# A change to a kernel

A Trainium2 kernel in raw Bass. Each change is traced through the code before it is run; then its result is given, and at the end why.

## The inputs

From the reference program:

~~~python
D_MODEL = 1024
BATCH = 1
SEQ = 512
DEPTH = 2
GRID_W = 64
D_MIX = D_MODEL
ATTN_WIDTH = D_MIX // 2
SSD_WIDTH = D_MIX - ATTN_WIDTH
HEAD_DIM = 64
N_Q_HEADS = ATTN_WIDTH // HEAD_DIM
N_KV_HEADS = 2
KV_WIDTH = N_KV_HEADS * HEAD_DIM
Q_BLOCK = 128
ROPE_THETA = 10000.0
ROPE_AXIS_DIM = HEAD_DIM // 2
SSD_HEAD_DIM = 64
SSD_HEADS = SSD_WIDTH // SSD_HEAD_DIM
SSD_GROUPS = 2
D_STATE = 128
D_CONV = 5
CONV_PAD = D_CONV // 2
CHUNK = 128
CONV_CH = SSD_WIDTH + 2 * SSD_GROUPS * D_STATE
DT_MIN = 0.001
DT_MAX = 0.1
D_IN_PROJ = ATTN_WIDTH + 2 * KV_WIDTH + SSD_WIDTH + CONV_CH + 2 * SSD_HEADS
D_FF = -(-8 * D_MODEL // (3 * 256)) * 256
EPS = 1e-6
SWA_Q_HEADS = 8
SWA_KV_HEADS = 2
WINDOW = 128
BLOCK = 128
DIFF_HEADS = 4
DIFF_QK_DIM = 64
DIFF_V_DIM = 2 * DIFF_QK_DIM
D_FF_2 = ((8 * D_MODEL // 3 + 127) // 128) * 128
CONV_WIDTH = 3
NEG = -1e30
SWA_Q = SWA_Q_HEADS * HEAD_DIM
SWA_KV = SWA_KV_HEADS * HEAD_DIM
DIFF_Q = DIFF_HEADS * 2 * DIFF_QK_DIM
def setup_inputs(seed=0):
    out = dict(first_inputs(seed))
    for name, value in second_inputs(seed + 1).items():
        if name != "x":
            out[name + "_2"] = value
    return out
def setup_inputs(seed=0):
    import zlib
    import numpy as np
    out = dict(_drawn_inputs(seed))
    spreads = {}
    factors = {'q_norm_w': 8.0,
     'k_norm_w': 8.0,
     'norm_ffn_w': 2.749,
     'g_attn_2': 2.987,
     'qn_a_2': 8.0,
     'kn_a_2': 8.0,
     'sink_2': 8.0,
     'qn_b_2': 7.747,
     'kn_b_2': 8.0,
     'lk2_2': 4.905,
     'subln_2': 3.865,
     'g_ffn_2': 3.123,
     'conv_b_2': 4.474}
    for name, (base, spread) in spreads.items():
        noise = np.random.default_rng([zlib.crc32(name.encode()), seed]).standard_normal(out[name].shape)
        drawn = base * np.exp(spread * noise) if base else spread * noise
        out[name] = __import__('jax').numpy.asarray(drawn.astype(out[name].dtype))
    for name, factor in factors.items():
        out[name] = (out[name] * factor).astype(out[name].dtype)
    return out
~~~

## The kernel

This version passes the check below. Parts that the changes do not touch are left out, as marked.

~~~python
from contextlib import ExitStack
import numpy as np
import concourse.bass as bass
from concourse import mybir
F32 = mybir.dt.float32
F32R = mybir.dt.float32r
BF16 = mybir.dt.bfloat16
ALU = mybir.AluOpType
ACT = mybir.ActivationFunctionType
AX = mybir.AxisListType
P = 128
D_MODEL, SEQ, LAYERS = 1024, 512, 2
KT = D_MODEL // P
TB = SEQ // P
HD = 64
# ... lines 16 to 18 left out
COLS = 256
GW = KT * COLS
QUARTERS = D_MODEL // COLS
IN_A, IN_B = 10, 9
# ... lines 23 to 52 left out
def build(nc, weights, params_a, params_b, consts, x_in, x_out):
    with ExitStack() as ctx:
# ... lines 55 to 82 left out
        neg_max = sb("neg_max", [P, 32])
# ... lines 84 to 97 left out
        h_mix_hi, h_mix_lo = mix["h_mix_hi"], mix["h_mix_lo"]
# ... lines 99 to 126 left out
        with ExitStack() as stage:
            B = overlay(stage, "space_b_early",
# ... lines 129 to 134 left out
            for n, shape, dt in (("b_va", [P, TB, 128], F32), ("b_vb", [P, TB, 512], F32),
                                 ("b_kd_hi", [P, 2, SEQ], F32R), ("b_kd_lo", [P, 2, SEQ], F32R)):
                B[n] = stage.enter_context(nc.sbuf_tensor(n, shape, dt))
# ... lines 138 to 151 left out
        banks = ctx.enter_context(nc.psum_tensor("bank", [P, 8, 512], F32))
        bank = [banks[:, j, :] for j in range(8)]
        def both_banks(pair, width):
            return banks[:, pair[0]:pair[1] + 1, 0:width]
# ... lines 156 to 183 left out
        t_done = sem("t_done")
        t_hi_done = sem("t_hi_done")
        t_free = sem("t_free")
        s_done, max_done, e_done, pt_done, o_done = (
            sem(n) for n in ("s_done", "max_done", "e_done", "pt_done", "o_done"))
# ... lines 189 to 192 left out
        ds_done, dmax_done, de_done, dw_done, dpt_done, dptc, do_done, do_free = (
            sem(n) for n in ("ds_done", "dmax_done", "de_done", "dw_done", "dpt_done", "dptc", "do_done", "do_free"))
# ... lines 195 to 207 left out
        d_done, sc_done, dec_ready, ym_done, yi_done, y_taken = (
            sem(n) for n in ("d_done", "sc_done", "dec_ready", "ym_done", "yi_done", "y_taken"))
# ... lines 210 to 261 left out
        def _(act):
# ... lines 263 to 268 left out
            def split_half(g, part):
                s = g % 2
                act.wait_ge(w_in[s], 16 * (g // 2))
                act.wait_ge(bank_done, 2 * (g - 2) + 2)
                cols = slice(part * GW // 2, (part + 1) * GW // 2)
                nc.scalar.activation(w_hi[s][:, cols], w_raw[s][:, cols], ACT.Copy)
                if part == 1:
                    act.drain().then_inc(w_hi_done, 1)
# ... lines 277 to 343 left out
            def tile_hi(count, base, dst, scale=None):
                act.wait_ge(t_done, base + count + 1)
                kw = {} if scale is None else {"scale": scale}
                nc.scalar.activation(dst, bank[turn_bank(base, count)][:, :], ACT.Identity, **kw).then_inc(t_hi_done, 1)
            def pair_exp(lay, i, par_, width, probs):
                act.wait_ge(max_done, 32 * lay + 2 * i + par_ + 1)
                if i >= 2:
                    act.wait_ge(pt_done, 32 * lay + 2 * (i - 2) + par_ + 1)
                c = 2 * i + par_
                nc.scalar.activation(probs[i % 2][par_][:, 0:width], bank[S_BANKS[i % 2][par_]][:, 0:width], ACT.Exp,
                                     bias=neg_max[:, c:c + 1], accum_out=denom[:, c:c + 1]).then_inc(e_done, 1)
            def pair_copy(lay, u, width, pts):
                act.wait_ge(pt_done, 32 * lay + 2 * u + 1)
                if u >= 2:
                    act.wait_ge(o_done, 32 * lay + 2 * (u - 2) + 2)
                nc.scalar.activation(pts[u % 2][0][:, 0:width], bank[PT_BANKS[0]][:, 0:width], ACT.Copy).then_inc(ptc[0], 1)
            def factors_copy(lay, t, r_sb):
                act.wait_ge(r_done, 4 * lay + t + 1)
                nc.scalar.activation(r_sb[:, :], bank[3][:, :], ACT.Copy).then_inc(r_taken, 1)
            def out_hi(lay, t, on, hi):
                act.wait_ge(o_free, 4 * lay + t + 1)
                nc.scalar.activation(hi[:, :, t * P:(t + 1) * P], on[:, :].rearrange("p (j q) -> p j q", q=P),
                                     ACT.Identity).then_inc(o_hi_done, 1)
# ... lines 367 to 390 left out
            def evict_pair(g, half, dst, func=ACT.Copy, squares=None, free_at=None):
                act.wait_ge(bank_done, done_with(g + 1, half))
                for t in (2 * half, 2 * half + 1):
                    j = pair_bank(g, t)
                    last = nc.scalar.activation(dst(t), bank[j][:, :], func, scale=rstd[:, t:t + 1])
                    if squares is not None:
                        if free_at is not None:
                            act.wait_ge(rope_ready, free_at + 5)
                        last = nc.scalar.activation(squares[:, t, 0:512], bank[j][:, :], ACT.Square, scale=rstd[:, t:t + 1])
                        act.drain().then_inc(hsq_done, 1)
                    last.then_inc(bank_free[j], 1)
                act.drain().then_inc(qk_raw, 1)
# ... lines 403 to 412 left out
            for lay in range(LAYERS):
# ... lines 414 to 429 left out
                def turned_hi(m):
                    tile_hi(m, 10 * lay, h_mix_hi[:, m, :])
# ... lines 432 to 460 left out
                nc.scalar.activation(tiny[:, 0:16], par[:, A_ALOG:A_ALOG + 16], ACT.Exp).then_inc(dt_s, 1)
# ... lines 462 to 473 left out
                def prefix_decays():
                    act.wait_ge(pfx_done, lay + 1)
                    nc.scalar.activation(A["a_pfx"][:, :], bank[4][:, 0:192], ACT.Exp).then_inc(pfx_ready, 1)
# ... lines 477 to 509 left out
                for m in range(4):
                    turned_hi(m)
                evict_z(0)
                conv_act(7)
                def decay(u):
                    w, d = divmod(u, 2)
# ... lines 516 to 522 stand in the diff
                        act.wait_ge(m_ready, 8 * lay + 2 * (c - 1))
                    at = 256 * (c % 2)
# ... lines 525 to 540 left out
                    act.drain().then_inc(yn_done, 1)
                def late_silu():
# ... lines 543 to 557 stand in the diff
                    if i >= 5 and i % 4 == 1:
                        factors_copy(lay, (i - 5) // 4, A["a_r"])
# ... lines 560 to 563 left out
                    if i >= 7 and i % 4 == 3:
                        out_hi(lay, (i - 7) // 4, A["a_on"], A["a_ot_hi"])
# ... lines 566 to 587 left out
            for l in range(LAYERS):
# ... lines 589 to 592 left out
                nc.scalar.activation(lam[:, 2:4], lam[:, 0:2], ACT.Exp).then_inc(lam_out, 1)
                split_hi(g0 + 2)
                act.wait_ge(rstd_ready, 2 * lay + 1)
                for half in range(2):
                    evict_pair(g0, half, lambda t: B["b_qa"][:, t, :], squares=B["b_squares"])
# ... lines 598 to 601 left out
                def turned_hi(m):
                    hi = B["b_kd_hi"][:, m, :] if m < 2 else h_mix_hi[:, m - 2, :] if m < 10 else B["b_kt_hi"][:, m - 10, :]
                    tile_hi(m, tb, hi)
                for at, name, squares, free_at in ((3, "b_qb", B["b_squares2"], None), (5, "b_kb", B["b_squares"], 13 * l + 8)):
                    split_hi(g0 + at + 2)
                    for half in range(2):
                        evict_pair(g0 + at, half, lambda t: B[name][:, t, :], squares=squares, free_at=free_at)
# ... lines 609 to 632 stand in the diff
                        act.wait_ge(dpt_done, 16 * l + i - 1)
# ... lines 634 to 639 stand in the diff
                        act.wait_ge(do_done, 16 * l + u - 1)
                    nc.scalar.activation(pts[0][u % 2][:, :], bank[(7, 0)[u % 2]][:, :], ACT.Copy).then_inc(dptc, 1)
                def diff_squares(t):
                    act.wait_ge(do_free, 4 * l + t + 1)
                    for h in range(4):
                        nc.scalar.activation(sq[0][:, h * P:(h + 1) * P], B["b_dm"][:, t, h * P:(h + 1) * P], ACT.Square,
# ... lines 646 to 656 stand in the diff
                for m in range(4):
                    tile_hi(14 + m, tb, h_mix_hi[:, 4 + m, :], mix_scale[:, 4 + m:5 + m])
                for g in range(QUARTERS):
                    after_out(lay, g0 + IN_B + g, 2 * g)
                feed_forward(lay, True)
        @block.vector
        def _(dve):
            def split_lo(g):
                s = g % 2
                cols = slice(0, width_of(g))
# ... lines 667 to 711 left out
            def tables(par, dst, kinds, rope0, axes):
# ... lines 713 to 715 left out
                for n, (wcol, factor) in enumerate(kinds):
# ... lines 717 to 719 left out
                    for a in range(axes):
# ... lines 721 to 726 left out
            def rope_stat(squares_at, t, H, col, squares):
                dve.wait_ge(hsq_done, squares_at)
                nc.vector.tensor_reduce(ssq[:, t, col:col + H], squares[:, t, 0:H * HD].rearrange("p (h d) -> p h d", d=HD), AX.X, ALU.add)
                dve.drain()
# ... lines 731 to 736 stand in the diff
                at = 0
                for raw, heads, kind, dsts in pieces:
                    x = raw.rearrange("p (h d) -> p h d", d=HD)
                    m = m1[:, at * HD:(at + heads) * HD].rearrange("p (h d) -> p h d", d=HD)
                    nc.vector.tensor_tensor(m, x, table[:, 2 * kind, t, :].unsqueeze(1).to_broadcast([P, heads, HD]), ALU.mult)
                    parts.append((x, m, heads, kind, dsts, at))
                    at += heads
                for x, m, heads, kind, dsts, at in parts:
                    s3 = sqs[:, at * HD:(at + heads) * HD].rearrange("p (h d) -> p h d", d=HD)
                    for a in range(axes):
                        for half in range(2):
                            to, of = (a * 2 + half) * e, (a * 2 + 1 - half) * e
# ... lines 749 to 754 stand in the diff
                dve.wait_ge(hrs_ready, count + 1)
                for x, m, heads, kind, dsts, at in parts:
                    r = head_rs[:, t, col + at:col + at + heads].unsqueeze(2).to_broadcast([P, heads, HD])
                    for d in dsts:
                        n = d.shape[-1] // HD
                        last = nc.vector.tensor_tensor(d.rearrange("p (h d) -> p h d", d=HD), m[:, 0:n, :], r[:, 0:n, :], ALU.mult)
                last.then_inc(rope_ready, 1)
            def tile_lo(count, base, hi, lo, scale=None):
                dve.wait_ge(t_hi_done, base + count + 1)
                src = bank[turn_bank(base, count)][:, :]
# ... lines 765 to 768 left out
            def pair_max(lay, i):
                for par_ in range(2):
                    c = 2 * i + par_
                    dve.wait_ge(s_done, 32 * lay + c + 1)
                    nc.vector.tensor_reduce(neg_max[:, c:c + 1], bank[S_BANKS[i % 2][par_]][:, :], AX.X, ALU.max,
                                            negate=True).then_inc(max_done, 1)
            def pair_copy(lay, u, width, pts):
                dve.wait_ge(pt_done, 32 * lay + 2 * u + 2)
                if u >= 2:
                    dve.wait_ge(o_done, 32 * lay + 2 * (u - 2) + 2)
                nc.vector.tensor_copy(pts[u % 2][1][:, 0:width], bank[PT_BANKS[1]][:, 0:width]).then_inc(ptc[1], 1)
# ... lines 780 to 783 left out
            def out_lo(lay, t, on, hi, lo):
                dve.wait_ge(o_hi_done, 4 * lay + t + 1)
                ts_ = slice(t * P, (t + 1) * P)
# ... lines 787 to 856 left out
            for lay in range(LAYERS):
# ... lines 858 to 862 left out
                tables(par, A["a_table"], [(A_QN, HD ** -0.5), (A_KN, 1.0)], C_ROPE, 2)
# ... lines 864 to 870 left out
                split_lo(g0 + 4)
# ... lines 872 to 880 stand in the diff
                    dve.drain()
# ... lines 882 to 896 left out
                def turned_lo(m):
                    tile_lo(m, 10 * lay, h_mix_hi[:, m, :], h_mix_lo[:, m, :])
# ... lines 899 to 941 left out
                rope_a(2)
# ... lines 943 to 950 left out
                conv_start(4)
# ... lines 952 to 962 stand in the diff
                for m in range(4):
                    turned_lo(m)
# ... lines 965 to 1031 left out
                def split_lo_quarter(g, n):
                    s, part = g % 2, n % 4
                    cols = slice(part * GW // 4, (part + 1) * GW // 4)
                    dve.wait_ge(w_hi_part, n + 1)
                    nc.vector.tensor_tensor(w_lo[s][:, cols], w_raw[s][:, cols], w_hi[s][:, cols].bitcast(F32), ALU.subtract)
                    if part == 3:
# ... lines 1038 to 1047 stand in the diff
                        nc.vector.reciprocal(recip[:, 8 * t:8 * t + 8], denom[:, 8 * t:8 * t + 8]).then_inc(recip_ready, 1)
                    if i < 16:
# ... lines 1050 to 1056 stand in the diff
                    if i == 18:
                        skip_operand(0)
# ... lines 1059 to 1067 left out
                for w in range(8):
                    c, v = divmod(w, 2)
# ... lines 1070 to 1103 left out
            for l in range(LAYERS):
# ... lines 1105 to 1110 left out
                nc.vector.tensor_reduce(lam[:, 0:2], tiny_wide(B)[:, 0:2 * HD].rearrange("p (j d) -> p j d", j=2), AX.X, ALU.add).then_inc(lam_in, 1)
# ... lines 1112 to 1123 left out
                def turned_lo(m):
                    hi, lo = ((B["b_kd_hi"][:, m, :], B["b_kd_lo"][:, m, :]) if m < 2
                              else (h_mix_hi[:, m - 2, :], h_mix_lo[:, m - 2, :]) if m < 10
                              else (B["b_kt_hi"][:, m - 10, :], B["b_kt_lo"][:, m - 10, :]))
                    tile_lo(m, tb, hi, lo)
                def rope_b(n, t):
                    col = (0, 10, 18)[n]
# ... lines 1131 to 1176 left out
                for m in range(2):
                    turned_lo(m)
                rope_b(2, 2)
                rope_b(2, 3)
                for m in range(2, 6):
                    turned_lo(m)
                base = 32 * lay
                def window_max(i):
                    for par_ in range(2):
                        c = 2 * i + par_
                        dve.wait_ge(s_done, base + c + 1)
                        nc.vector.tensor_reduce(neg_max[:, c:c + 1], bank[S_BANKS[i % 2][par_]][:, 0:window(i // 4)[1] * P + 1],
                                                AX.X, ALU.max, negate=True).then_inc(max_done, 1)
                def window_recip(t):
# ... lines 1191 to 1198 stand in the diff
                    if i < 16:
# ... lines 1200 to 1215 stand in the diff
                    dve.drain()
                    nc.vector.scalar_tensor_tensor(tiny[:, i:i + 1], recip[:, 2 * i + 1:2 * i + 2], lam[:, 5:6],
                                                   denom[:, 2 * i:2 * i + 1], ALU.mult, ALU.mult)
                    dve.drain()
                    p1, p2 = probs[i % 2][0][:, :], probs[i % 2][1][:, :]
# ... lines 1221 to 1232 left out
                def norm_diff(t):
                    dve.wait_ge(gn_rs, 8 + 4 * l + t + 1)
# ... lines 1235 to 1241 stand in the diff
                    if 1 <= i <= 16:
                        diff_coef(i - 1)
# ... lines 1244 to 1253 left out
                for m in range(4):
                    tile_lo(14 + m, tb, h_mix_hi[:, 4 + m, :], h_mix_lo[:, 4 + m, :], mix_scale[:, 4 + m:5 + m])
# ... lines 1256 to 1260 left out
                dve.wait_ge(w_ready, g0 + IN_B + 2)
# ... lines 1262 to 1267 left out
        def _(pool):
# ... lines 1269 to 1286 left out
            for lay in range(LAYERS):
# ... lines 1288 to 1323 left out
                def both_sides(w):
                    pool.wait_ge(dec_ready, 16 * lay + 2 * w + 2)
# ... lines 1326 to 1334 left out
            for l in range(LAYERS):
                lay = l + LAYERS
                norm(2 * lay)
                for n, col in enumerate((0, None, 10, 18)):
                    for t in range(TB):
                        if col is not None:
                            count = 8 + 13 * l + (0, 0, 5, 9)[n] + t
                            pool.wait_ge(hvar_ready, count + 1)
# ... lines 1343 to 1377 left out
        def _(pe):
            mm = nc.tensor.matmul
# ... lines 1380 to 1385 left out
            def open_bank(j, g):
                if uses(j, g) > 0:
                    pe.wait_ge(bank_free[j], uses(j, g))
            def token_half(g, half):
                s = g % 2
                open_bank(2 * s + half, g)
                for t in (2 * half, 2 * half + 1):
                    out = bank[2 * s + half][:, (t % 2) * COLS:(t % 2) * COLS + COLS]
                    for k in range(KT):
                        ts_, ws = slice(t * P, (t + 1) * P), slice(k * COLS, (k + 1) * COLS)
# ... lines 1396 to 1398 left out
            def pair_half(g, second, half, n=None, width=2 * COLS, ahead=None):
                s = (g + second) % 2
                for t in (2 * half, 2 * half + 1):
# ... lines 1402 to 1406 left out
                    for kk in range(4):
# ... lines 1408 to 1410 left out
                        ts_, ws = slice(t * P, (t + 1) * P), slice(kk * width, (kk + 1) * width)
# ... lines 1412 to 1414 left out
            def first_pair():
                for k in range(KT):
# ... lines 1417 to 1425 left out
                    for t in range(TB):
                        ts_, ws = slice(t * P, (t + 1) * P), slice(kk * 2 * COLS, (kk + 1) * 2 * COLS)
# ... lines 1428 to 1469 left out
            def pair_scores(lay, i, windows, q_of, k_of, masked):
                base = 32 * lay
                t, j = divmod(i, 4)
                k0, nb = window(t) if windows else (0, TB)
                if i >= 2:
                    pe.wait_ge(e_done, base + 2 * (i - 2) + 2)
                qs, ks = slice(t * P, (t + 1) * P), slice(k0 * P, (k0 + nb) * P)
                qh, ql = q_of(j)
                for n in range(3):
                    for par_ in range(2):
                        rows = slice(par_ * HD, (par_ + 1) * HD)
                        kh, kl = k_of((j // 2) ^ par_)
                        q_, k_ = ((qh, kh), (qh, kl), (ql, kh))[n]
                        last = mm(bank[S_BANKS[i % 2][par_]][:, 0:nb * P], q_[rows, qs], k_[rows, ks],
                                  start=(n == 0), stop=(n == 2 and not masked))
                        if n == 2 and not masked:
                            last.then_inc(s_done, 1)
                if masked:
                    for par_ in range(2):
                        rows = slice(par_ * HD, (par_ + 1) * HD)
                        head = B_SINK + 2 * j + par_
                        mm(bank[S_BANKS[i % 2][par_]][:, nb * P:nb * P + 1], par_b[rows, lay - LAYERS, head:head + 1].to_broadcast([HD, P]),
                           ident[rows, par_ * HD:par_ * HD + 1], start=False, stop=False)
                    for par_ in range(2):
                        outer = [b for b in range(nb) if k0 + b != t]
                        for b in outer:
# ... lines 1496 to 1512 stand in the diff
                            if u >= 1:
                                pe.wait_ge(ptc[par_], 16 * lay + u)
                            for b in range(nb):
                                last = nc.tensor.transpose(bank[PT_BANKS[par_]][:, b * P:(b + 1) * P],
                                                           probs[u % 2][par_][:, b * P:(b + 1) * P], ident)
                            last.then_inc(pt_done, 1)
                    if i >= 5 and i % 4 == 1:
# ... lines 1520 to 1523 left out
                        for j in range(4):
                            for par_ in range(2):
# ... lines 1526 to 1529 left out
                    if i >= 3:
# ... lines 1531 to 1535 left out
                        for par_ in range(2):
                            pe.wait_ge(ptc[par_], 16 * lay + u + 1)
# ... lines 1538 to 1545 left out
            def w_out(lay, g0, base, n, ot_hi, ot_lo, src, mixed, count, high_banks, rows_begun):
# ... lines 1547 to 1560 left out
                for g in (g0 + 1,) if rows_begun else (g0, g0 + 1):
# ... lines 1562 to 1564 left out
                    for half in range(2):
                        part(g, half, range(4))
                        if g == g0 + 1:
                            if half == 0:
                                pe.wait_ge(mixed, count)
# ... lines 1570 to 1608 left out
            for lay in range(LAYERS):
# ... lines 1610 to 1649 left out
                def turn_key(m):
                    turn(m, base, lambda t: A["a_kdup"][:, t, m * HD:m * HD + P])
                def turn_query(m):
                    turn(2 + m, base, lambda t: A["a_q"][:, t, m * P:(m + 1) * P])
                def query_rows(j):
                    return h_mix_hi[:, 2 + j, :], h_mix_lo[:, 2 + j, :]
                def key_rows(m):
                    return h_mix_hi[:, m, :], h_mix_lo[:, m, :]
# ... lines 1658 to 1663 stand in the diff
                        feature_half(g0 + 4 + g, half, h_mix_hi, h_mix_lo, KT)
                        if g == 2:
# ... lines 1666 to 1670 left out
                for second in range(2):
                    enter(g0 + 8 + second)
                    for half in range(2):
# ... lines 1674 to 1676 left out
                        elif half == 0:
# ... lines 1678 to 1681 left out
                            for m in range(2):
                                turn_key(m)
                            for m in range(2):
# ... lines 1685 to 1703 stand in the diff
                    mm(bank[j][:, :], A_UNITS[q][n][:, (u % 4) * P:(u % 4 + 1) * P], A_ROWS[q][:, :], start=False, stop=True).then_inc(d_done, 1)
                def scores(c):
                    if c >= 1:
                        pe.wait_ge(sm_ready, 4 * lay + c)
                    ls = slice(c * P, (c + 1) * P)
                    for g in range(2):
                        at = 256 * (c % 2) + g * P
                        last = mm(bank[1][:, at:at + P], A["a_bct"][:, g, ls], A["a_bct"][:, 2 + g, ls], start=True, stop=True)
# ... lines 1712 to 1739 left out
                def y_products(w):
                    c, g = divmod(w, 2)
                    pe.wait_ge(m_ready, 8 * lay + w + 1)
                    for h in range(4):
                        cols = slice((4 * g + h) * HD, (4 * g + h + 1) * HD)
                        last = mm(bank[Y_BANKS[c % 2]][:, cols], A[f"a_mx{w % 2}"][:, h * P:(h + 1) * P],
                                  A["a_x"][:, c, cols], start=False, stop=True, skip_group_check=True)
                    last.then_inc(ym_done, 1)
                def out_rows(half, k):
                    ws = slice(k * COLS + half * P, k * COLS + half * P + P)
                    three(bank[half][:, :], w_hi[0][:, ws], w_lo[0][:, ws], A["a_ot_hi"][:, k, :], A["a_ot_lo"][:, k, :], k == 0, False)
                def last_but_one():
                    exponents(0)
                def last():
                    exponents(1)
                    scores(0)
# ... lines 1756 to 1762 stand in the diff
                skip_term(0)
# ... lines 1764 to 1771 stand in the diff
                    if w == 1:
                        states(2, 0)
# ... lines 1774 to 1776 left out
                    if w in (2, 3, 5, 7):
                        carried((2, 3, 5, 7).index(w))
# ... lines 1779 to 1782 left out
                    if w == 2:
                        enter(g0 + IN_A)
# ... lines 1785 to 1795 stand in the diff
            for l in range(LAYERS):
                lay = l + LAYERS
# ... lines 1798 to 1812 left out
                kd_hi, kd_lo, kt_hi, kt_lo = B["b_kd_hi"], B["b_kd_lo"], B["b_kt_hi"], B["b_kt_lo"]
                def query_rows(j):
                    return h_mix_hi[:, j, :], h_mix_lo[:, j, :]
                def key_rows(m):
# ... lines 1817 to 1831 left out
                            turn(2 + m, base, lambda t: B["b_qa"][:, t, m * P:(m + 1) * P])
                    pair_half(g0 + 7, second, 1, ahead=first_scores if second == 1 else None)
# ... lines 1834 to 1842 stand in the diff
                    turn(6 + n, base, lambda t: src[:, t, m * P:(m + 1) * P])
                def turn_first_query():
                    open_bank(3, g0 + IN_B)
                    pe.wait_ge(rope_ready, ropes + 9)
                    turn_diff(0)
                def turn_last_query():
                    pe.wait_ge(r_taken, 4 * lay + 1)
                    turn_diff(3)
                def turn_first_key():
                    pe.wait_ge(rope_ready, ropes + 13)
                    turn_diff(4)
                def turn_second_key():
                    pe.wait_ge(r_taken, 4 * lay + 2)
                    turn_diff(5)
                def turn_last_key():
                    pe.wait_ge(r_taken, 4 * lay + 3)
# ... lines 1859 to 1886 stand in the diff
                        if u >= 2:
                            pe.wait_ge(dptc, 16 * l + u - 1)
                        for b in range(TB):
                            last = nc.tensor.transpose(bank[(7, 0)[u % 2]][:, b * P:(b + 1) * P],
                                                       probs[u % 2][0][:, b * P:(b + 1) * P], ident)
                        last.then_inc(dpt_done, 1)
                    if i >= 3:
                        u = i - 3
                        t, h = divmod(u, 4)
# ... lines 1896 to 1902 left out
                        for b in range(TB):
                            last = mm(bank[DO_BANKS[t % 2]][:, h * P:(h + 1) * P], pts[0][u % 2][:, b * P:(b + 1) * P],
                                      B["b_vb"][:, b, h * P:(h + 1) * P], start=(b == 0), stop=(b == TB - 1))
                        last.then_inc(do_done, 1)
                w_out(lay, g0 + IN_B, base, 14, B["b_ot_hi"], B["b_ot_lo"], B["b_dm"], mix_ready, l + 1, (do_free, 4 * l + 3), False)
                feed_forward(lay)
def width_of(g):
    return 4 * KVD if g in [FIRST[lay] + n for lay in range(LAYERS) for n in (2, 3)] else GW
# ... lines 1911 to 1916 stand in the diff
DS_BANKS = ((5, 6), (1, 2))
PT_BANKS = (7, 2)
DO_BANKS = (3, 4)
TURN_A = (5, 6, 7, 4, 7, 4, 5, 6, 5, 6)
TURN_B = (5, 6, 7, 4, 5, 6) + (3,) * 8 + (5, 6, 5, 6)
E_BANKS = (5, 6)
ST_BANKS = (3, 2)
Y_BANKS = (7, 4)
def pair_tiles(tiles, name):
    return [[tiles[f"{name}{slot}{par_}"] for par_ in range(2)] for slot in range(2)]
def window(t):
    first = max(t - 1, 0)
    return first, min(t + 1, TB - 1) - first + 1
def _constants():
    i = np.arange(P)
    r, c = i[:, None], i[None, :]
    parts = [(r == c), (r <= c), (r > c), (r < c), (r >= c)]
    cols = [p.astype(np.float32) for p in parts]
# ... lines 1935 to 1957 left out
    for kind, w, cols, rows in parts:
# ... lines 1959 to 1964 left out
def _layer(w_in, plan, w_out, gate, upw, down):
    every = slice(None)
    parts = []
# ... lines 1968 to 1997 left out
        both = i["w_up_2"][l]
# ... lines 1999 to 2026 left out
~~~

## The check

Each version is built for the chip and then run in the instruction-level simulator with its race detector on. The run must end, and the outputs must be finite and agree with the reference within bounds. A version can fail by a data race, a semaphore race, a deadlock, NaN or inf, wrong values, a read of memory that it has not written, or a refusal by the build. The simulator fills memory that was never written with NaN and refuses most reads of bytes that still belong to an earlier tile.

## Change 1, to the kernel above

~~~diff
--- before.py
+++ after.py
@@ -516,7 +516,7 @@
                     act.wait_ge(d_done, 16 * lay + u + 1)
                     if w >= 2:
                         act.wait_ge(m_ready, 8 * lay + w - 1)
-                    nc.scalar.activation(A[f"a_e{w % 2}{d}"][:, :], bank[E_BANKS[u % 2]][:, :], ACT.Exp).then_inc(dec_ready, 1)
+                    nc.scalar.activation(A[f"a_e{w % 2}{d}"][:, :], bank[exponent_bank(u)][:, :], ACT.Exp).then_inc(dec_ready, 1)
                 def take_scores(c):
                     act.wait_ge(sc_done, 4 * lay + c + 1)
                     if c >= 2:
@@ -543,15 +543,19 @@
                     act.wait_ge(z_raw, lay + 1)
                     nc.scalar.activation(A["a_silu_z"][:, 2:4, :], A["a_silu_z"][:, 2:4, :], ACT.Silu).then_inc(z_done, 1)
                 probs, pts = pair_tiles(A, "a_p"), pair_tiles(A, "a_pt")
-                for i in range(20):
-                    if i == 1:
-                        for m in (4, 5):
-                            turned_hi(m)
+                pair_exp(lay, 0, 0, 512, probs)
+                pair_exp(lay, 0, 1, 512, probs)
+                pair_exp(lay, 1, 0, 512, probs)
+                pair_exp(lay, 1, 1, 512, probs)
+                for m in (4, 5):
+                    turned_hi(m)
+                pair_copy(lay, 0, 512, pts)
+                for i in range(2, 20):
                     if 4 <= i < 12:
                         split_quarter(lay, g0 + 9 + i // 4, i % 4)
                     if i < 16:
                         pair_exp(lay, i, 0, 512, probs)
-                    if 2 <= i < 18:
+                    if 3 <= i < 18:
                         pair_copy(lay, i - 2, 512, pts)
                     if i < 16:
                         pair_exp(lay, i, 1, 512, probs)
@@ -609,24 +613,8 @@
                     split_hi(g0 + at + 3)
                 for m in range(6):
                     turned_hi(m)
-                for half in range(2):
-                    evict_pair(g0 + 7, half, lambda t: B["b_vb"][:, t, :])
+                evict_pair(g0 + 7, 0, lambda t: B["b_vb"][:, t, :])
                 probs, pts = pair_tiles(B, "b_p"), pair_tiles(B, "b_pt")
-                for i in range(20):
-                    if i in (4, 5, 8, 9):
-                        split_half(g0 + IN_B + i // 8, i % 2)
-                    if i - 1 in TURN_STEPS:
-                        turned_hi(6 + TURN_STEPS.index(i - 1))
-                    if i < 16:
-                        pair_exp(lay, i, 0, window(i // 4)[1] * P + 1, probs)
-                    if 2 <= i < 18:
-                        pair_copy(lay, i - 2, window((i - 2) // 4)[1] * P, pts)
-                    if i < 16:
-                        pair_exp(lay, i, 1, window(i // 4)[1] * P + 1, probs)
-                    if i >= 5 and i % 4 == 1:
-                        factors_copy(lay, (i - 5) // 4, B["b_r"])
-                    if i >= 7 and i % 4 == 3:
-                        out_hi(lay, (i - 7) // 4, B["b_on"], B["b_ot_hi"])
                 def diff_exp(i, c):
                     act.wait_ge(dmax_done, 32 * l + 2 * i + c + 1)
                     if i >= 2 and c == 0:
@@ -634,6 +622,28 @@
                     n = 2 * i + c
                     nc.scalar.activation(probs[i % 2][c][:, :], bank[DS_BANKS[i % 2][c]][:, :], ACT.Exp,
                                          bias=neg_max[:, n:n + 1], accum_out=denom[:, n:n + 1]).then_inc(de_done, 1)
+                for par_ in range(2):
+                    pair_exp(lay, 0, par_, window(0)[1] * P + 1, probs)
+                evict_pair(g0 + 7, 1, lambda t: B["b_vb"][:, t, :])
+                pair_copy(lay, 0, window(0)[1] * P, pts)
+                for i in range(1, 20):
+                    if i in (4, 5, 8, 9):
+                        split_half(g0 + IN_B + i // 8, i % 2)
+                    if i - 1 in TURN_STEPS:
+                        turned_hi(6 + TURN_STEPS.index(i - 1))
+                    if i < 16:
+                        pair_exp(lay, i, 0, window(i // 4)[1] * P + 1, probs)
+                    if 3 <= i < 18:
+                        pair_copy(lay, i - 2, window((i - 2) // 4)[1] * P, pts)
+                    if i < 16:
+                        pair_exp(lay, i, 1, window(i // 4)[1] * P + 1, probs)
+                    if i >= 5 and i % 4 == 1:
+                        factors_copy(lay, (i - 5) // 4, B["b_r"])
+                    if i == 18:
+                        diff_exp(0, 0)
+                        diff_exp(0, 1)
+                    if i >= 7 and i % 4 == 3:
+                        out_hi(lay, (i - 7) // 4, B["b_on"], B["b_ot_hi"])
                 def diff_copy(u):
                     act.wait_ge(dpt_done, 16 * l + u + 1)
                     if u >= 2:
@@ -646,11 +656,11 @@
                                              accum_out=ssq[:, t, h:h + 1])
                     act.drain().then_inc(dsq_done, 1)
                 for i in range(20):
-                    if i < 16:
+                    if 1 <= i < 16:
                         diff_exp(i, 0)
                     if 2 <= i < 18:
                         diff_copy(i - 2)
-                    if i < 16:
+                    if 1 <= i < 16:
                         diff_exp(i, 1)
                     if i >= 7 and i % 4 == 3:
                         diff_squares((i - 7) // 4)
@@ -731,6 +741,8 @@
                 nc.vector.tensor_scalar(ssq[:, t, col:col + H], ssq[:, t, col:col + H], 1.0 / HD, EPS,
                                         ALU.mult, ALU.add).then_inc(hvar_ready, 1)
             def rope(count, t, H, col, sqs, m1, pieces, table, axes):
+                rope_finish(count, t, H, col, sqs, m1, rope_products(t, sqs, m1, pieces, table, axes))
+            def rope_products(t, sqs, m1, pieces, table, axes):
                 e = HD // axes // 2
                 dve.drain()
                 parts = []
@@ -749,6 +761,8 @@
                             nc.vector.tensor_tensor(s3[:, :, to:to + e], x[:, :, of:of + e],
                                                     table[:, 2 * kind + 1, t, to:to + e].unsqueeze(1).to_broadcast([P, heads, e]),
                                                     ALU.mult)
+                return parts
+            def rope_finish(count, t, H, col, sqs, m1, parts):
                 dve.drain()
                 nc.vector.tensor_tensor(m1[:, 0:H * HD], m1[:, 0:H * HD], sqs[:, 0:H * HD], ALU.add)
                 dve.drain()
@@ -872,9 +886,14 @@
                 def rope_a(t):
                     for n in ((0, 1) if t == 0 else (t + 1,) if t < 3 else ()):
                         rope_stat(8 * lay + 4 + n + 1, n, 10, 0, A["a_squares"])
-                    rope(4 * lay + t, t, 10, 0, A["a_sqs"], A["a_m1"],
-                         [(A["a_q"][:, t, :], 8, 0, [A["a_q"][:, t, :]]),
-                          (A["a_k"][:, t, :], 2, 1, [A["a_kdup"][:, t, 0:P], A["a_kdup"][:, t, P:P + HD]])], A["a_table"], 2)
+                    finish_a(t, products_a(t))
+                def products_a(t):
+                    return rope_products(t, A["a_sqs"], A["a_m1"],
+                                         [(A["a_q"][:, t, :], 8, 0, [A["a_q"][:, t, :]]),
+                                          (A["a_k"][:, t, :], 2, 1, [A["a_kdup"][:, t, 0:P], A["a_kdup"][:, t, P:P + HD]])],
+                                         A["a_table"], 2)
+                def finish_a(t, parts):
+                    rope_finish(4 * lay + t, t, 10, 0, A["a_sqs"], A["a_m1"], parts)
                 def conv_start(m):
                     g, half = g0 + 4 + m // 2, m % 2
                     j = 2 * (g % 2) + half
@@ -952,11 +971,12 @@
                 conv_taps(3)
                 split_lo(g0 + 8)
                 conv_start(5)
-                rope_a(3)
                 conv_taps(4)
                 conv_start(6)
+                last_tile = products_a(3)
                 conv_taps(5)
                 conv_start(7)
+                finish_a(3, last_tile)
                 split_lo(g0 + 9)
                 conv_taps(6)
                 conv_taps(7)
@@ -1038,10 +1058,12 @@
                         dve.drain().then_inc(w_ready, 1)
                 pts = pair_tiles(A, "a_pt")
                 pair_max(lay, 0)
+                pair_max(lay, 1)
                 take_gate()
+                pair_copy(lay, 0, 512, pts)
                 for m in (4, 5):
                     turned_lo(m)
-                for i in range(1, 19):
+                for i in range(2, 19):
                     if i >= 5 and i % 4 == 1:
                         t = (i - 5) // 4
                         dve.wait_ge(e_done, 32 * lay + 8 * t + 8)
@@ -1050,7 +1072,7 @@
                         pair_max(lay, i)
                     if 5 <= i < 13:
                         split_lo_quarter(g0 + 10 + (i - 5) // 4, 8 * lay + i - 5)
-                    if 2 <= i < 18:
+                    if 3 <= i < 18:
                         pair_copy(lay, i - 2, 512, pts)
                     if i == 9:
                         state_coefs()
@@ -1191,8 +1213,13 @@
                     c = slice(8 * t, 8 * t + 8)
                     dve.wait_ge(e_done, base + 8 * t + 8)
                     nc.vector.reciprocal(recip[:, c], denom[:, c]).then_inc(recip_ready, 1)
+                def diff_max(i):
+                    dve.wait_ge(ds_done, 32 * l + 2 * i + 2)
+                    nc.vector.tensor_reduce(neg_max[:, 2 * i:2 * i + 2], both_banks(DS_BANKS[i % 2], 512),
+                                            AX.X, ALU.max, negate=True).then_inc(dmax_done, 2)
                 probs, pts = pair_tiles(B, "b_p"), pair_tiles(B, "b_pt")
                 window_max(0)
+                pair_copy(lay, 0, window(0)[1] * P, pts)
                 for i in range(1, 19):
                     if i >= 5 and i % 4 == 1:
                         window_recip((i - 5) // 4)
@@ -1200,16 +1227,14 @@
                         window_max(i)
                     if i - 1 in TURN_STEPS:
                         turned_lo(6 + TURN_STEPS.index(i - 1))
-                    if 2 <= i < 18:
+                    if 3 <= i < 18:
                         pair_copy(lay, i - 2, window((i - 2) // 4)[1] * P, pts)
+                    if i == 18:
+                        diff_max(0)
                     if i >= 6 and i % 4 == 2:
                         normalise(lay, (i - 6) // 4, B["b_r"], B["b_on"])
                     if i >= 8 and i % 4 == 0:
                         out_lo(lay, (i - 8) // 4, B["b_on"], B["b_ot_hi"], B["b_ot_lo"])
-                def diff_max(i):
-                    dve.wait_ge(ds_done, 32 * l + 2 * i + 2)
-                    nc.vector.tensor_reduce(neg_max[:, 2 * i:2 * i + 2], both_banks(DS_BANKS[i % 2], 512),
-                                            AX.X, ALU.max, negate=True).then_inc(dmax_done, 2)
                 def diff_coef(i):
                     dve.wait_ge(de_done, 32 * l + 2 * i + 2)
                     nc.vector.reciprocal(recip[:, 2 * i:2 * i + 2], denom[:, 2 * i:2 * i + 2])
@@ -1235,7 +1260,7 @@
                     d3 = B["b_dm"][:, t, :].rearrange("p (h d) -> p h d", d=P)
                     nc.vector.tensor_tensor(d3, d3, head_rs[:, t, 0:4].unsqueeze(2).to_broadcast([P, 4, P]), ALU.mult)
                 for i in range(20):
-                    if i < 16:
+                    if 1 <= i < 16:
                         diff_max(i)
                     if i == 0:
                         out_lo(lay, 3, B["b_on"], B["b_ot_hi"], B["b_ot_lo"])
@@ -1496,17 +1521,17 @@
                             last = mm(bank[S_BANKS[i % 2][par_]][:, b * P:(b + 1) * P], id_bf[:, :], mask_bf[:, k0 + b - t + 1, :],
                                       start=False, stop=(b == outer[-1]))
                         last.then_inc(s_done, 1)
-            def pair_attention(lay, windows, q_of, k_of, v_of, masked, probs, pts, between, behind):
+            def pair_attention(lay, windows, q_of, k_of, v_of, masked, probs, pts, between, behind, turn_step):
                 base = 32 * lay
                 def blocks(u):
                     return window(u // 4) if windows else (0, TB)
                 for i in range(19):
                     if i in between:
                         between[i]()
-                    if 1 <= i < 16:
+                    if (1 if windows else 2) <= i < 16:
                         pair_scores(lay, i, windows, q_of, k_of, masked)
-                    if 2 <= i < 18:
-                        u = i - 2
+                    if i in turn_step:
+                        u = turn_step.index(i)
                         nb = blocks(u)[1]
                         for par_ in range(2):
                             pe.wait_ge(e_done, base + 2 * u + par_ + 1)
@@ -1658,6 +1683,9 @@
                 def first_scores():
                     pe.wait_ge(t_free, base + 4)
                     pair_scores(lay, 0, False, query_rows, key_rows, False)
+                    open_bank(0, g0 + 10)
+                    open_bank(1, g0 + 10)
+                    pair_scores(lay, 1, False, query_rows, key_rows, False)
                 for g in range(4):
                     enter(g0 + 4 + g)
                     for half in range(2):
@@ -1685,19 +1713,17 @@
                                 turn_query(m)
                 turn_query(2)
                 turn_query(3)
-                def second_scores():
-                    open_bank(0, g0 + 10)
-                    open_bank(1, g0 + 10)
+                def first_turns():
+                    open_bank(2, g0 + 10)
                 def third_scores():
                     pe.wait_ge(t_free, base + 5)
-                    open_bank(2, g0 + 10)
                     open_bank(3, g0 + 10)
                 def fourth_scores():
                     pe.wait_ge(t_free, base + 6)
                 def exponents(u):
-                    j = E_BANKS[u % 2]
-                    if u >= 2:
-                        pe.wait_ge(dec_ready, 16 * lay + u - 1)
+                    j = exponent_bank(u)
+                    if u >= 3:
+                        pe.wait_ge(dec_ready, 16 * lay + (u - 2 if u < 5 else u - 1))
                     q, n = u // 8, (u // 4) % 2
                     pe.wait_ge(rank_ready, 6 * lay + (2, 3, 5, 6)[u // 4])
                     mm(bank[j][:, :], id_bf[:, :], mask_bf[:, 2 * (u % 2), :].unsqueeze(1).to_broadcast([P, 4, P]), start=True, stop=False)
@@ -1756,7 +1782,9 @@
                 pair_attention(lay, False, query_rows, key_rows,
                                lambda g, b: A["a_v"][:, b, g * HD:(g + 1) * HD], False,
                                pair_tiles(A, "a_p"), pair_tiles(A, "a_pt"),
-                               {1: second_scores, 2: third_scores, 3: fourth_scores, 17: last_but_one, 18: last}, {})
+                               {1: first_turns, 2: third_scores, 3: fourth_scores, 17: last_but_one, 18: last}, {},
+                               [1, 2] + list(range(4, 18)))
+                exponents(2)
                 pe.wait_ge(r_taken, 4 * lay + 4)
                 states(0, 0)
                 states(0, 1)
@@ -1764,8 +1792,9 @@
                 for w in range(8):
                     c, v = divmod(w, 2)
                     if w < 7:
-                        exponents(2 * w + 2)
                         exponents(2 * w + 3)
+                    if w < 6:
+                        exponents(2 * w + 4)
                     if w == 0:
                         states(1, 0)
                         states(1, 1)
@@ -1785,11 +1814,12 @@
                         pe.wait_ge(o_ready, 4 * lay + 4)
                     if 2 <= w < 6:
                         out_rows(0, w - 2)
-                    if w >= 6:
+                    if w == 6:
                         pe.wait_ge(sm_ready, 4 * lay + 4)
-                        out_rows(1, 2 * w - 12)
-                        out_rows(1, 2 * w - 11)
+                        out_rows(1, 0)
                     y_products(w)
+                for k in range(1, 4):
+                    out_rows(1, k)
                 pe.wait_ge(dec_ready, 16 * lay + 16)
                 w_out(lay, g0 + IN_A, base, 6, A["a_ot_hi"], A["a_ot_lo"], A["a_silu_z"], yn_done, 4 * lay + 4, (yi_free, 4 * lay + 4), True)
                 feed_forward(lay)
@@ -1834,9 +1864,9 @@
                 def second_scores():
                     for j in range(2):
                         open_bank(j, g0 + IN_B)
+                    open_bank(2, g0 + IN_B)
                 def third_scores():
                     pe.wait_ge(qk_raw, 10 + 10 * l + 4)
-                    open_bank(2, g0 + IN_B)
                 def turn_diff(n):
                     m = n % 4
                     src = B[("b_qb", "b_kb")[n // 4]]
@@ -1859,28 +1889,31 @@
                     turn_diff(7)
                 def turned(n):
                     pe.wait_ge(t_free, base + 6 + n)
+                def diff_scores(i):
+                    t, h = divmod(i, 4)
+                    if i >= 2:
+                        pe.wait_ge(de_done, 32 * l + 2 * (i - 2) + 2)
+                    ts_ = slice(t * P, (t + 1) * P)
+                    for n, (qt, kt) in enumerate(((h_mix_hi, kt_hi), (h_mix_hi, kt_lo), (h_mix_lo, kt_hi))):
+                        for c in range(2):
+                            rows = slice(c * HD, (c + 1) * HD)
+                            last = mm(bank[DS_BANKS[i % 2][c]][:, :], qt[rows, 4 + h, ts_], kt[rows, h, :],
+                                      start=(n == 0), stop=(n == 2))
+                            if n == 2:
+                                last.then_inc(ds_done, 1)
                 pair_attention(lay, True, query_rows, key_rows,
                                lambda g, b: B["b_va"][:, b, g * HD:(g + 1) * HD], True,
                                pair_tiles(B, "b_p"), pair_tiles(B, "b_pt"),
                                {1: second_scores, 2: third_scores, 5: lambda: turned(3), 9: lambda: turned(5),
                                 13: lambda: turned(7), 17: lambda: turned(8)},
                                {1: turn_first_query, 2: lambda: turn_diff(1), 3: lambda: turn_diff(2), 6: turn_last_query,
-                                7: turn_first_key, 10: turn_second_key, 11: lambda: turn_diff(6), 14: turn_last_key})
+                                7: turn_first_key, 10: turn_second_key, 11: lambda: turn_diff(6), 14: turn_last_key, 17: lambda: diff_scores(0)},
+                               [1] + list(range(3, 18)))
                 pe.wait_ge(qk_raw, 10 + 10 * (l + 1))
                 probs, pts = pair_tiles(B, "b_p"), pair_tiles(B, "b_pt")
                 for i in range(19):
-                    if i < 16:
-                        t, h = divmod(i, 4)
-                        if i >= 2:
-                            pe.wait_ge(de_done, 32 * l + 2 * (i - 2) + 2)
-                        ts_ = slice(t * P, (t + 1) * P)
-                        for n, (qt, kt) in enumerate(((h_mix_hi, kt_hi), (h_mix_hi, kt_lo), (h_mix_lo, kt_hi))):
-                            for c in range(2):
-                                rows = slice(c * HD, (c + 1) * HD)
-                                last = mm(bank[DS_BANKS[i % 2][c]][:, :], qt[rows, 4 + h, ts_], kt[rows, h, :],
-                                          start=(n == 0), stop=(n == 2))
-                                if n == 2:
-                                    last.then_inc(ds_done, 1)
+                    if 1 <= i < 16:
+                        diff_scores(i)
                     if 2 <= i < 18:
                         u = i - 2
                         pe.wait_ge(dw_done, 16 * l + u + 1)
@@ -1911,6 +1944,8 @@
 TURN_STEPS = (1, 2, 3, 6, 7, 10, 11, 14)
 def turn_bank(base, count):
     return (TURN_A if base < 20 else TURN_B)[count]
+def exponent_bank(u):
+    return 0 if u == 2 else E_BANKS[u % 2 if u < 2 else (u - 3) % 2]
 def tiny_wide(B):
     return B["b_m1"]
 S_BANKS = ((5, 6), (0, 1))
~~~

### Trace

1. Hunks in order.
 - ACT `decay`: reads `exponent_bank(u)`, which is bank 0 for u = 2 and bank 5 or 6 otherwise.
 - ACT stage A: exps of pairs 0 and 1 first, then `turned_hi(4)`, `turned_hi(5)`, then `pair_copy(0)`; the loop starts at 2.
 - ACT stage B: half 1 of `evict_pair(g0 + 7)` moves behind the exps of pair 0; `pair_copy(0)` moves early; `diff_exp(0, c)` goes to i = 18.
 - DVE: `rope` is split into products and finish; `rope_a(3)` is spread over the conv calls.
 - DVE stage A: `pair_max(0)`, `pair_max(1)`, `take_gate()`, `pair_copy(0)`, then `turned_lo(4)`, `turned_lo(5)`.
 - DVE stage B: early `pair_copy(0)`; `diff_max(0)` at i = 18.
 - PE `pair_attention`: probability transposes follow `turn_step`.
 - PE stage A: scores of pair 1 join `first_scores`; `second_scores` becomes `first_turns`; exponents and `out_rows` are rearranged.
 - PE stage B: `open_bank(2)` moves earlier; `diff_scores(0)` runs behind step 17.
 - Constants: `exponent_bank` is new.

2. Turn schedule counts. Stage A has `[1, 2] + list(range(4, 18))`: 2 + 14 = 16 entries. Step 1 gives u = 0, step 2 gives u = 1, step 4 gives u = 2, step 17 gives u = 15. Stage B has `[1] + list(range(3, 18))`: 16 entries; step 3 gives u = 1 and step 17 gives u = 15. `pt_done` rises by 2 per pair in order, as the copies expect. The counts agree.

3. Stage A, bank of the first probability transpose. At step 1 u = 0 and the target is `bank[PT_BANKS[par_]]` with `PT_BANKS = (7, 2)`: par 0 writes bank 7. Who used bank 7 last? PE calls `turn_query(2)` and `turn_query(3)` before `pair_attention`, and `turn_query(m)` is `turn(2 + m, ...)`, so these are tiles 4 and 5. `TURN_A = (5, 6, 7, 4, 7, 4, ...)` puts tile 4 in bank 7 and tile 5 in bank 4; base is 10 * lay, 0 or 10, below 20, so TURN_A applies. The readers of tile 4 are `tile_hi` on ACT and `tile_lo` on DVE, both from `bank[turn_bank(base, count)]`.

4. What orders those readers before the transpose? The wait for tile 4 to be free is `pe.wait_ge(t_free, base + 5)`. It stands in `third_scores`, run at step 2. Before the change u = 0 also ran at step 2, after that wait. Now u = 0 runs at step 1, where `between[1]` is `first_turns`, holding only `open_bank(2, g0 + 10)`, a wait on `bank_free[2]`. `first_scores` has `t_free >= base + 4`, which covers tiles 0 to 3. For u = 0 there is no `ptc` wait (`u >= 1`), and the remaining wait is `e_done >= base + 1`.

5. Could `e_done >= 1` imply that tile 4 has been read? ACT order is exp(0,0), exp(0,1), exp(1,0), exp(1,1), then `turned_hi(4)`. The first exp increments `e_done` to 1 before ACT reaches `turned_hi(4)`. It waits only for `max_done >= 1`, which DVE gives in `pair_max(0)`, ahead of its own `turned_lo(4)`. Thus neither engine's read lies before the semaphore that releases PE. The par 0 transposes may write bank 7 while ACT reads it or before. The waits inside `open_bank(2)` concern the gate eviction; `take_gate` on DVE also stands before `turned_lo(4)`, and nothing printed puts `turned_hi(4)` before it on ACT. The ACT read in `tile_hi` and the PE write are unordered.

6. DVE side by hand, lay = 0. After `take_gate()`, `pair_copy(0)` waits `pt_done >= 2`: both transposes of u = 0 are finished, bank 7 included. Only then does `turned_lo(4)` read bank 7. So on every schedule DVE subtracts `h_mix_hi` tile 4 from transposed probabilities of pair 0, not from the query tile. `h_mix_lo[:, 4, :]` then holds wrong data, and scores of pair 2 (`query_rows(2)`, row 4) take it. That would be wrong values, if the run got that far.

7. Does it deadlock before? PE step 1 needs `e_done` 1 and 2, which ACT gives from scores already issued. PE step 2 waits `t_free >= 5`; DVE passes `pair_copy(0)` on `pt_done` 2 and ACT passes `turned_hi(4)` on `t_done` 5, so tile 4 is freed. ACT `pair_copy(0)` needs `pt_done` 1, present. No cycle appears there. The opening of banks 0 and 1 inside `first_scores` depends on hidden eviction lines of the gate pair; the position of `ahead` is left out too. The printed ACT order has `evict_z(0)` before the exps and DVE has `take_gate` behind `pair_max(1)`; if bank 0 or 1 belonged to the half that `take_gate` drains, this would block. `pair_bank` is not printed, so this stays open.

8. Stage B, same question. Tile 2 of `TURN_B` is in bank 7. DVE runs `turned_lo` for 2 to 5 before `window_max(0)`, whose `max_done` gates the exp and `e_done`. The transpose is ordered behind that read. Bank 2 is opened at step 1, ahead of the par 1 transpose; ACT's late eviction needs only `bank_done` from matmuls issued earlier. Closed.

9. Exponents. u = 2 writes bank 0 after `pair_attention`, where PE waited for `e_done` 32 at u = 15, so scores 15 have been read. u = 3 waits dec_ready 1 (bank 5, from u = 0), u = 4 waits 2 (bank 6, u = 1), u = 5 waits 4 (bank 5, u = 3), u = 15 waits 14 (u = 13). `out_rows(0, 0)` at w = 2 reuses bank 0, long after dec_ready 3. The trips give 3 to 15 odd and 4 to 14 even: complete.

10. `diff_scores(0)` sits behind step 17 in banks 5 and 6; scores 14 there were read by `e_done` 30. DVE `diff_max(0)` rewrites `neg_max` columns 0 and 1 after `ds_done` 2, itself behind all exps; `window_recip(3)` at i = 17 has read `denom` before `diff_exp(0)` writes it. Those close. The rope split keeps `a_m1` and `a_sqs` between products and finish; whether conv calls touch them is left out.

11. Weighing: the unguarded write of bank 7 at stage A step 1, lay 0, is met first, with ACT's `tile_hi` read of tile 4 not ordered against it, in the same bank and partitions. The race detector should report it before the corrupted lo tile can reach an output. The wrong values of step 6 come behind it, and a hang from the hidden gate banks is a lesser possibility. The forecast is a data race on PSUM bank 7.

Verdict before the run: it fails with a data race (chance of passing: 4 in 100).

### Result

The version failed with a data race.

~~~text
PsumBankConflict: PSUM bank conflict (core 0): PE WRITE(bank) and the earlier Activation READ(bank) both use PSUM bank 7, partitions 0-31, and nothing orders them: the earlier instruction is Activation instruction #99 and engine PE is only synchronized with Activation instructions through #95.
Prior Instruction I-666 : ACT Activation wait:S[t_done]>=5 out=[dt.float32r@h_mix_hi_set+2048:[[4096, 128], [1, 512]]] in=[dt.float32@bank_set+3584:[[4096, 128], [1, 512]], 0, 1, 0] func=ActivationFunctionType.Identity  update:S[t_hi_done]++1
Current Instruction I-8484 :  PE Matmult wait:S[e_done]>=1 out=[dt.float32@bank_set+3584:[[4096, 128], [1, 128]]] in=[dt.float32@cst_set:[[1932, 128], [1, 128]], dt.float32@a_p00_set:[[512, 128], [1, 128]]] start_tensor_calc=True stop_tensor_calc=True is_transpose=True tile_size=(128, 128) tile_position=(0, 0) 
~~~

## Trying a fix

Steps 3 to 5 found it: I-8484 is the step 1 transpose, released by `e_done` 1, and I-666 is `turned_hi(4)`, ACT #99 behind synchronized #95. PE needs `t_free` at `base + 5`; step 6's DVE order must then put `turned_lo(4)` before `pair_copy(0)`, or both engines block.

~~~diff
--- before.py
+++ after.py
@@ -1061,7 +1061,7 @@
                 pair_max(lay, 1)
                 take_gate()
-                pair_copy(lay, 0, 512, pts)
                 for m in (4, 5):
                     turned_lo(m)
+                pair_copy(lay, 0, 512, pts)
                 for i in range(2, 19):
                     if i >= 5 and i % 4 == 1:
@@ -1715,4 +1715,5 @@
                 turn_query(3)
                 def first_turns():
+                    pe.wait_ge(t_free, base + 5)
                     open_bank(2, g0 + 10)
                 def third_scores():
~~~

PE now writes bank 7 only after DVE freed tile 4, which itself follows ACT's read. DVE reaches that read without needing a transpose: scores 0 and 1 and tiles 4 and 5 are already issued. ACT already reads both tiles before its copy, so no cycle shows. The remaining risk is later: overlaid tiles, the left-out rank producers behind the earlier exponents, and the conv calls between the rope halves. A pass is likelier than not. Chance of passing: 77 in 100.

The patched version passed the check.

The pass confirms the order that the patch supplies: tile 4 is freed, then bank 7 is overwritten; no chip ran it. The patch cures the fault and keeps u = 0 at step 1. It gives up starting those transposes before tile 4 is split, and it holds DVE's copy behind tile 5 too, which bank 7 does not need. That `tile_lo` raises `t_free` rests on left-out lines. Neither hunk was tested alone.

## Why change 1 failed

A write that replaces a tile in a PSUM bank has to be ordered after every reader of that tile. The PSUM page of the Trainium skill adds that colliding accesses raise an error and can give wrong data. Before the change u = 0 ran at step 2, behind the `t_free` wait in `third_scores`.

A chip would be harmed: DVE reads tile 4 only after `pair_copy(lay, 0, 512, pts)`, hence after the overwrite. The code decides this.

The trace in hindsight. Steps 4 and 5 decided it, and the message names that pair.

Step 6's wrong values follow from the code but were not run. The patched version lacks that fault, with the new wait on PE and `turned_lo(4)` ahead of the copy.

Step 7 left a hang over banks 0 and 1 open. PE got past `first_scores` to I-8484, and the patched version keeps those two `open_bank` calls and ran to its end, so it is settled. Step 5's remark that `open_bank(2)` concerns the gate rested on hidden lines; the message shows that it does not order the ACT read. Step 10's doubt on `a_m1` and `a_sqs` is settled for the simulator by the pass.

To carry over. When a PSUM write is moved to an earlier step, find the last tile held in its bank and check that some wait, direct or through another engine's order, still puts that tile's readers before the write, and that none of those readers stands in its own engine's order behind a wait on the new write.
